# A change to a kernel

A Trainium2 kernel in raw Bass. Each change is traced through the code before it is run; then its result is given, and at the end why.

## The inputs

From the reference program:

~~~python
D_MODEL = 1024
BATCH = 1
SEQ = 256
DEPTH = 2
EPS = 1e-5
HEAD_DIM = 64
SSD_HEADS = 8
SSD_WIDTH = SSD_HEADS * HEAD_DIM
SSD_GROUPS = 2
SSD_STATE = 128
SSD_CHUNK = 128
CONV_K = 4
XBC_WIDTH = SSD_WIDTH + 2 * SSD_GROUPS * SSD_STATE
MOBA_HEADS = 4
MOBA_WIDTH = MOBA_HEADS * HEAD_DIM
MOBA_BLOCK = 256
MOBA_TOPK = 3
MOBA_QBLOCK = 64
SWA_HEADS = 4
SWA_KV_HEADS = 2
SWA_WIDTH = SWA_HEADS * HEAD_DIM
SWA_KV_WIDTH = SWA_KV_HEADS * HEAD_DIM
SWA_WINDOW = 128
SWA_BLOCK = 128
MIX_WIDTH = SSD_WIDTH + MOBA_WIDTH + SWA_WIDTH
N_IN = SSD_WIDTH + XBC_WIDTH + SSD_HEADS + 3 * MOBA_WIDTH + SWA_WIDTH + 2 * SWA_KV_WIDTH
PEER_HEADS = 8
PEER_TOPK = 16
PEER_NKEYS = 128
PEER_EXPERTS = PEER_NKEYS * PEER_NKEYS
PEER_DKEY = 256
PEER_HALF = PEER_DKEY // 2
PEER_CHUNK = 128
NSA_HEADS = 8
NSA_HEAD_DIM = 64
NSA_KV_HEADS = 2
NSA_GROUP = NSA_HEADS // NSA_KV_HEADS
NSA_WIDTH = NSA_HEADS * NSA_HEAD_DIM
KV_WIDTH = NSA_KV_HEADS * NSA_HEAD_DIM
CMP_LEN = 32
CMP_STRIDE = 16
def setup_inputs(seed=0):
    out = dict(first_inputs(seed))
    for name, value in second_inputs(seed + 1).items():
        if name != "x":
            out[name + "_2"] = value
    return out
def setup_inputs(seed=0):
    import zlib
    import numpy as np
    out = dict(_drawn_inputs(seed))
    spreads = {}
    factors = {'norm2_g': 2.884,
     'conv_b': 4.935,
     'ssd_norm_g': 3.953,
     'moba_norm_g': 4.514,
     'swa_sinks': 3.444,
     'swa_norm_g': 4.372,
     'ffn1_pre_g_2': 2.911,
     'ffn1_post_g_2': 3.714,
     'nsa_out_g_2': 3.427,
     'ret_gn_g_2': 6.096,
     'mix_post_g_2': 3.098,
     'xa_pre_g_2': 3.483,
     'xa_post_g_2': 3.343,
     'ffn2_pre_g_2': 5.3,
     'ffn2_post_g_2': 7.359}
    for name, (base, spread) in spreads.items():
        noise = np.random.default_rng([zlib.crc32(name.encode()), seed]).standard_normal(out[name].shape)
        drawn = base * np.exp(spread * noise) if base else spread * noise
        out[name] = __import__('jax').numpy.asarray(drawn.astype(out[name].dtype))
    for name, factor in factors.items():
        out[name] = (out[name] * factor).astype(out[name].dtype)
    return out
~~~

## The kernel

This version passes the check below. Parts that the changes do not touch are left out, as marked.

~~~python
from contextlib import ExitStack
import concourse.bass as bass
import numpy as np
from concourse import mybir
F32 = mybir.dt.float32
F32R = mybir.dt.float32r
BF16 = mybir.dt.bfloat16
U32 = mybir.dt.uint32
ALU = mybir.AluOpType
ACT = mybir.ActivationFunctionType
AX = mybir.AxisListType
P = 128
DEPTH = 2
D = 1024
T = 256
TT = T // P
KC = D // P
NBLK = 512
# ... lines 19 to 48 left out
R2 = dict(zip(["f1", "mix", "xa", "f2", "nsa", "ret", "end"], np.cumsum([0, D, D, D, D, 512, 512]).tolist()))
K2 = dict(zip(["f1", "mix", "xa", "mem", "f2", "pe", "w2", "end"], np.cumsum([0, 8, 8, 8, 8, 8, 32, 256]).tolist()))
# ... lines 51 to 64 left out
    def fill(self, name, n, bank=None, times=1, parts=0, of=None):
        for i in range(n):
            b = self.next if bank is None else bank + i
            if bank is None:
                self.next = (b + 1) % 8
            self.fills[name, i] = (b, self.count[b], self.fill_count[b])
            self.count[b] += times
            if parts:
                self.last_part[name, i] = of or name, i if parts == 1 else i // 2 * parts + parts - 1
            else:
                self.fill_count[b] += times
# ... lines 76 to 109 left out
    p.fill("wq", 8, parts=1)
    p.fill("s", 8)
    p.fill("eT", 2, bank=4)
    p.fill("acc", 4, bank=4)
    p.fill("U", 2, bank=0, times=TURNS, parts=1)
    p.fill("G", 2, bank=2, times=GROUPS)
    p.per_slot = len(p.tiles) // RING
    p.turns = len(p.parts) // 4 + TURNS
    p.turn_base = 0
    assert len(p.tiles) % RING == 0 and len(p.parts) % 4 == 0
    return p
def plan_second(first):
    p = Plan([DEPTH * c for c in first.count], 0)
    p.fill_base = [DEPTH * c for c in first.fill_count]
    for f in ("f1", "f2"):
        if f == "f2":
            for name, n in (("nin", 10), ("nint", 6), ("cw1", 4), ("nout", 4), ("xk", 4), ("xv", 4), ("xq", 4),
                            ("xo", 4)):
                p.parted(name, n)
            p.fill("nT", 4)
            p.fill("nin", 10, parts=1)
            p.fill("nint", 6, parts=2)
            p.fill("hid", 1, parts=4, of="cw1")
            p.fill("hidT", 1)
            p.fill("kc", 1)
            p.fill("cS", 1)
            p.fill("wS", NSA_H)
            p.fill("cPT", 1)
            p.fill("cO", 2)
            p.fill("wPT", NSA_H)
            p.fill("wO", 2)
            p.fill("lS", NSA_H)
            p.fill("rS", RH)
            p.fill("lPT", NSA_H)
            p.fill("lO", 2)
            p.fill("rO", 2)
            p.fill("oT", 4)
            p.fill("nout", 4, parts=2)
            p.fill("xT", 4)
            p.fill("xk", 4, parts=1)
            p.fill("xv", 4, parts=2)
            p.fill("xq", 4, parts=1)
            p.fill("xS", XH)
            p.fill("xPT", XH)
            p.fill("xO", XH)
            p.fill("xo", 4, parts=2)
        p.parted(f + "gu", FC)
        p.parted(f + "d", 12)
        p.fill(f + "T", 4)
        p.fill(f + "gu", FC, parts=1)
        p.fill(f + "d", 4, parts=6)
    p.turns = len(p.parts) // 4
    p.turn_base = DEPTH * first.turns
    assert len(p.parts) % 4 == 0
    return p
def expert_order():
    order = [(0, t, u) for t in range(AHEAD) for u in range(2)]
    for t in range(TURNS):
        if AHEAD + t < TURNS:
            order += [(0, AHEAD + t, u) for u in range(2)]
        order += [(1, t, u) for u in range(2)]
    return order
class At:
    def __init__(self, plan, l, banks_filled, banks_emptied, tiles_landed, tiles_used, ps, ring, part):
        self.plan, self.l, self.part = plan, l, part
        self.bf, self.be, self.tl, self.tu = banks_filled, banks_emptied, tiles_landed, tiles_used
        self.ps, self.ring = ps, ring
    def bank(self, name, i=0):
        return self.ps[:, self.plan.fills[name, i][0], :]
    def _use(self, name, i, it):
        b, n, _ = self.plan.fills[name, i]
        return b, self.l * self.plan.count[b] + it + (self.plan.bank_base[b] + n)
    def free(self, name, i=0, it=0):
        b, n = self._use(name, i, it)
        return self.be[b], n + 1
    def filled(self, name, i=0, it=0):
        if (name, i) in self.plan.last_part:
            return self.part(self.plan, self.l, *self.plan.last_part[name, i]).done()
        b, _, n = self.plan.fills[name, i]
        return self.bf[b], self.l * self.plan.fill_count[b] + it + (self.plan.fill_base[b] + n + 1)
    def emptied(self, name, i=0, it=0):
        b, n = self._use(name, i, it)
        return self.be[b], n + 2
# ... lines 193 to 242 left out
def two_mixers_and_peer_then_nsa_retention_memory(nc, a, out, gates_dram, mem_dram):
# ... lines 244 to 246 left out
    with ctx:
# ... lines 248 to 267 left out
        colp = sb("colp", K2["end"])
# ... lines 269 to 283 left out
        def S(name):
            if name not in signals:
                signals[name] = sem(name)
            return signals[name]
        def expert_part(l, it, n):
            return Part(l * first.turns + it + (first.turns - TURNS), n, piece_sems)
        def part(plan, l, name, i, after=0):
# ... lines 291 to 364 left out
        memT2 = (parts_at("memT_upper", [P, KC, T], work_at),
# ... lines 366 to 387 left out
        cPad = view(mod, R2["end"] + 484, 512)
# ... lines 389 to 406 left out
        def _(sp):
# ... lines 408 to 416 left out
            with sp.Fori(0, DEPTH) as l:
                k = at(first, l)
                for (name, i), n in first.tiles.items():
# ... lines 420 to 423 left out
                    sp.sem_inc(S("held"), 1)
# ... lines 425 to 427 left out
                sp.sem_inc(S("held"), 1)
                load_raw(first, l, a["parts1"])
                def spill(n):
                    for j in range(2):
                        sp.wait_ge(*k.emptied("G", j, 2 * n + 1))
# ... lines 433 to 462 left out
        def _(g):
            for b in range(8):
                g.sem_inc(banks_emptied[b], 1)
            for s in range(RING):
                g.sem_inc(tiles_used[s], 1)
            g.sem_inc(S("first_done"), 1)
            g.sem_inc(S("second_done"), 1)
            g.sem_inc(lower_ready, RAW)
            g.sem_inc(upper_used, SPLIT)
            g.sem_inc(parts_done, SPLIT)
            for b in range(2):
                g.sem_inc(gates_spilled[b], 16)
# ... lines 475 to 483 left out
        def _(pe):
            mm = nc.tensor.matmul
            def transposes(k, name, src, signal, value):
                for t in range(TT):
                    pe.wait_ge(S(signal), value + (t + 1))
                    pe.sem_inc(S("held"), 1)
# ... lines 490 to 498 left out
            def scaled_transposes(k, name, value):
                for t in range(TT):
                    pe.wait_ge(S("diag"), value + (t + 1))
                    pe.sem_inc(S("held"), 1)
                    for i in range(4):
                        if t == 0:
                            pe.wait_ge(*k.free(name, i))
                        for e in range(2):
                            c = 2 * i + e
                            m = mm(k.bank(name, i)[:, (2 * e + t) * P:(2 * e + t + 1) * P],
                                   x[:, t, c * P:(c + 1) * P], diag[:, t, :], start=True, stop=True,
                                   skip_group_check=True)
                        if t == TT - 1:
                            m.then_inc(k.fill_sem(name, i), 1)
            def wait_for_half(fresh, half, c):
                k, name, signal, value = fresh
                if half == 0:
                    pe.wait_ge(S(signal), value + (c // 2 + 1))
                else:
                    pe.wait_ge(*k.emptied(name, c // 2))
            def halves_of(p_, c):
                return (w[:, p_.r % SPLIT, :].rearrange("p (c n) -> p c n", c=c) for w in (upper, lower))
            def by_feature(p_, bank, src, fresh=None):
                up, lo = halves_of(p_, KC)
                pe.wait_ge(*p_.upper())
                for e in range(2):
                    for n in range(2):
                        for c in range(KC):
                            if fresh and e == 0 and c % 2 == 0:
                                wait_for_half(fresh, n, c)
                            s_ = src[n] if fresh else src[1 - n]
# ... lines 530 to 538 left out
            def parts_by_feature(k, l, name, i, src=hT2, fresh=None):
                pe.wait_ge(*k.free(name, i))
                by_feature(part(k.plan, l, name, i), k.bank(name, i), src, fresh if i == 0 else None)
            def parts_by_token(k, l, name, tile, fill, tiles=2, chunks=KC, cols=NBLK, src=hT2, fresh=None):
                for t in range(TT):
                    pe.wait_ge(*k.free(name, fill + t))
                for i in range(tiles):
                    p_ = part(k.plan, l, name, tile + i)
                    up, lo = halves_of(p_, 4)
                    mine = range(4 * i, min(4 * i + 4, chunks))
                    pe.wait_ge(*p_.upper())
                    for t in range(TT):
                        for n in range(2):
                            for c in mine:
                                if fresh and t == 0 and c % 2 == 0:
                                    wait_for_half(fresh, n, c)
                                s_ = src[n] if fresh else src[1 - n]
                                m = mm(k.bank(name, fill + t)[:, 0:cols], s_[:, c, t * P:(t + 1) * P],
                                       up[:, c - 4 * i, 0:cols], start=(n == 0 and c == 0), stop=False,
                                       skip_group_check=True)
                    m.then_inc(upper_used, 1)
                    pe.wait_ge(*p_.lower())
                    for t in range(TT):
                        for c in mine:
                            m = mm(k.bank(name, fill + t)[:, 0:cols], src[0][:, c, t * P:(t + 1) * P],
                                   lo[:, c - 4 * i, 0:cols], start=False, stop=(c == chunks - 1),
                                   skip_group_check=True)
                    m.then_inc(parts_done, 1)
# ... lines 567 to 583 left out
            with pe.Fori(0, DEPTH) as l:
                k = at(first, l)
                for i in range(12):
# ... lines 587 to 592 left out
                    if i == 0:
                        pe.wait_ge(S("mod_bias"), l * 16 + 16)
                        pe.sem_inc(S("held"), 1)
# ... lines 596 to 602 left out
                parts_by_token(k, l, "win", 0, 0, src=hT1, fresh=(k, "hT", "upper1", l * 12))
                for i in range(8):
                    parts_by_feature(k, l, "winf", i, src=hT1)
                parts_by_token(k, l, "wint", 0, 0, cols=392, src=hT1)
                pe.wait_ge(*k.emptied("winf", 4))
                pe.wait_ge(*k.emptied("winf", 5))
# ... lines 609 to 611 left out
                pe.wait_ge(*k.emptied("winf", 6))
                pe.wait_ge(*k.emptied("winf", 7))
# ... lines 614 to 634 left out
                pe.wait_ge(*k.emptied("wint", 0))
                pe.wait_ge(*k.emptied("wint", 1))
                for i in range(ATT_H):
                    pe.wait_ge(*k.emptied("mPT", i))
# ... lines 639 to 646 left out
                for i in range(ATT_H):
                    pe.wait_ge(*k.emptied("sPT", i))
# ... lines 649 to 678 left out
                parts_by_token(k, l, "wout", 0, 0, src=hT1, fresh=(k, "yT", "upper1", l * 12 + 4))
                parts_by_token(k, l, "wout", 2, 2, src=hT1)
                transposes(k, "h2T", h, "h2", l * TT)
                for i in range(8):
                    parts_by_feature(k, l, "wq", i, src=hT1, fresh=(k, "h2T", "upper1", l * 12 + 8))
                for i in range(8):
                    pe.wait_ge(*k.emptied("wq", i))
# ... lines 686 to 753 left out
            with pe.Fori(0, DEPTH) as l:
                k = at(second, l)
                def ffn(f, n):
                    scaled_transposes(k, f + "T", (l * 4 + n) * TT)
                    for i in range(FC):
                        parts_by_feature(k, l, f + "gu", i, fresh=(k, f + "T", "upper_gain", (l * 4 + n) * 4))
                    for i in range(FC - 8, FC):
                        pe.wait_ge(*k.emptied(f + "gu", i))
                    for nb in range(2):
                        parts_by_token(k, l, f + "d", 6 * nb, 2 * nb, tiles=6, chunks=FC, src=hid2)
                ffn("f1", 0)
                scaled_transposes(k, "nT", (l * 4 + 1) * TT)
                for i in range(10):
                    parts_by_feature(k, l, "nin", i, fresh=(k, "nT", "upper_gain", (l * 4 + 1) * 4))
                parts_by_token(k, l, "nint", 0, 0)
                parts_by_token(k, l, "nint", 2, 2)
                parts_by_token(k, l, "nint", 4, 4, cols=280)
# ... lines 771 to 788 left out
                pe.wait_ge(*k.emptied("hid"))
                pe.sem_inc(S("held"), 1)
# ... lines 791 to 795 left out
                pe.wait_ge(*k.emptied("hidT"))
                w2 = colp[:, K2["w2"]:K2["end"]].rearrange("p (s k d) -> p s k d", s=2, k=2)
# ... lines 798 to 808 left out
                pe.wait_ge(*k.emptied("kc"))
# ... lines 810 to 820 left out
                for i in range(8, 10):
                    pe.wait_ge(*k.emptied("nin", i))
                for i in range(6):
                    pe.wait_ge(*k.emptied("nint", i))
# ... lines 825 to 828 left out
                def all_values(name, exp_signal, c0):
# ... lines 830 to 834 left out
                    for i in range(NSA_H):
                        pe.wait_ge(*k.emptied(name + "PT", i))
                        c = c0 + (i // 4) * HD
                        m = three_blocks(k.bank(name + "O", 0)[:, i * HD:(i + 1) * HD],
                                         k.bank(name + "O", 1)[:, i * HD:(i + 1) * HD], PT[:, i, :],
                                         vt2[:, 0, c:c + HD], vt2[:, 1, c:c + HD])
                    pe.drain().then_inc(k.fill_sem(name + "O", 0), 1)
                    pe.drain().then_inc(k.fill_sem(name + "O", 1), 1)
                all_scores("wS", 2)
                pe.wait_ge(S("cprob"), l + 1)
                pe.wait_ge(*k.free("cPT"))
                for j in range(4):
                    m = nc.tensor.transpose(k.bank("cPT")[:, j * P:(j + 1) * P], cPad[:, j * P:(j + 1) * P], ident)
                m.then_inc(k.fill_sem("cPT"), 1)
                pe.wait_ge(*k.emptied("cPT"))
                for t in range(TT):
                    pe.wait_ge(*k.free("cO", t))
                    for g_ in range(2):
                        m = mm(k.bank("cO", t)[:, g_ * T:(g_ + 1) * T], cPT[:, (2 * t + g_) * P:(2 * t + g_ + 1) * P],
                               vcbd[:, g_, :, :].rearrange("p r d -> p (r d)"), start=True, stop=True,
                               skip_group_check=True)
                    m.then_inc(k.fill_sem("cO", t), 1)
                all_values("w", "wexp", 2 * HD)
                all_scores("lS", 0)
                for i in range(RH):
                    pe.wait_ge(*k.free("rS", i))
                    b = k.bank("rS", i)
                    mm(b[:, 0:T], kr[:, i, 0:P], qr[:, i, :], start=True, stop=True, skip_group_check=True)
                    mm(b[:, T:3 * P], kr[:, i, P:T], qr[:, i, P:T], start=True, stop=True, skip_group_check=True)\
                        .then_inc(k.fill_sem("rS", i), 1)
                all_values("l", "lexp", 0)
                pe.wait_ge(*k.free("rO", 0))
                pe.wait_ge(*k.free("rO", 1))
                for i in range(RH):
                    pe.wait_ge(*k.emptied("rS", i))
                    c = slice(i * P, (i + 1) * P)
                    three_blocks(k.bank("rO", 0)[:, c], k.bank("rO", 1)[:, c], rS[:, i, :], vr[:, 0, c], vr[:, 1, c])
                pe.drain().then_inc(k.fill_sem("rO", 0), 1)
                pe.drain().then_inc(k.fill_sem("rO", 1), 1)
# ... lines 874 to 889 stand in the diff
                for i in range(XH):
                    pe.wait_ge(*k.emptied("xq", i))
                    pe.wait_ge(*k.free("xS", i))
                    for t in range(TT):
                        for c in range(2):
                            m = mm(k.bank("xS", i)[:, t * T:(t + 1) * T], qx[:, 2 * i + c, t * P:(t + 1) * P],
                                   kx[:, 2 * i + c, :], start=(c == 0), stop=(c == 1), skip_group_check=True)
                    m.then_inc(k.fill_sem("xS", i), 1)
                for i in range(XH):
                    pe.wait_ge(S("xprob"), l * XH + (i + 1))
                    pe.wait_ge(*k.free("xPT", i))
                    for j in range(4):
                        m = nc.tensor.transpose(k.bank("xPT", i)[:, j * P:(j + 1) * P],
                                                Px[:, i, (j % 2) * T + (j // 2) * P:][:, 0:P], ident)
                    m.then_inc(k.fill_sem("xPT", i), 1)
                for i in range(XH):
                    pe.wait_ge(*k.emptied("xPT", i))
                    pe.wait_ge(*k.free("xO", i))
                    for e in range(2):
                        for c in range(2):
                            v0 = i * 2 * P + e * P
                            m = mm(k.bank("xO", i)[:, e * T:(e + 1) * T], vx[:, c, v0:v0 + P],
                                   PTx[:, i, c * T:(c + 1) * T], start=(c == 0), stop=(c == 1),
                                   skip_group_check=True)
                    m.then_inc(k.fill_sem("xO", i), 1)
                parts_by_token(k, l, "xo", 0, 0, fresh=(k, "xO", "upper2", l * 8 + 4))
                parts_by_token(k, l, "xo", 2, 2)
                ffn("f2", 3)
        @block.scalar
        def _(act):
            f = nc.scalar.activation
            def root(tag, value):
                act.wait_ge(S(tag + "_inv_var"), value)
                f(RS, RR, ACT.Sqrt).then_inc(S(tag + "_rstd"), 1)
            def square_sum(src, junk, col):
# ... lines 925 to 959 left out
            with act.Fori(0, DEPTH) as l:
# ... lines 961 to 979 left out
                def ahead(name, first_, n=1):
                    parts_ahead(first, l, name, first_, n)
# ... lines 982 to 984 left out
                for i in range(4):
                    act.wait_ge(*k.emptied("mT", i))
# ... lines 987 to 1043 left out
                for n, (layer, t, u) in enumerate(expert_order()):
# ... lines 1045 to 1054 left out
                    if n == 2 * AHEAD:
# ... lines 1056 to 1058 left out
                        act.dma_start(colp[:, 0:K2["end"]], a["col2"][0]).then_inc(S("col_in"), 16)
                act.wait_ge(S("fin_in"), l * 16 + 16)
                act.wait_ge(S("col_in"), l * 16 + 16)
            def rows(l, name, n, signal):
                act.dma_start(mod[:, R2[name]:R2[name] + n],
                              a["row2"][bass.ds(l, 1), R2[name]:R2[name] + n].broadcast_to([P, n]))\
# ... lines 1065 to 1076 left out
            act.dma_start(mod[:, R2["end"]:R2["end"] + 484], a["const2"][:, C2["cbias"]:C2["ret"]])\
                .then_inc(S("const2_in"), 16)
            with act.Fori(0, DEPTH) as l:
                k = at(second, l)
                def upper_gains(name, g0):
                    for i in range(4):
                        act.wait_ge(*k.filled(name, i))
                        act.sem_inc(S("held"), 1)
                        for c in (2 * i, 2 * i + 1):
                            m = f(hT_up[:, c, :], k.bank(name, i)[:, (c % 2) * T:(c % 2 + 1) * T], ACT.Copy,
                                  scale=colp[:, g0 + c:g0 + c + 1])
                        m.then_inc(S("upper_gain"), 1)
                def ahead(name, first_, n=1):
                    parts_ahead(second, l, name, first_, n)
                def before(n, t):
                    act.wait_ge(S("x_new"), (l * 4 + n) * TT + (t + 1))
                    square_sum(x[:, t, :], h[:, t, :], 4 + t)
                    deviation(2 + t, 4 + t, EPS2_COL)
                def after(n, name, i, factor):
                    if i == 2:
                        act.wait_ge(S("first_half"), (l * 4 + (n + 1)) * TT)
                        act.sem_inc(S("held"), 1)
# ... lines 1099 to 1102 left out
                for t in range(TT):
                    before(0, t)
# ... lines 1105 to 1107 left out
                act.sem_inc(S("held"), 1)
                def ffn(name, n):
                    upper_gains(name + "T", K2[name])
                    if name == "f1":
                        upper_part(part(second, l, "f1gu", 1))
                    else:
                        for i in range(4):
                            act.wait_ge(*k.emptied("f2T", i))
                        act.dma_start(colp[:, 0:K2["end"]],
                                      a["col2"][bass.ds(l + 1, 1)].rearrange("o p n -> p (o n)"))\
                            .then_inc(S("col_in"), 16)
                    for i in range(0, FC, 2):
                        ahead(name + "gu", i)
                        act.wait_ge(*k.filled(name + "gu", i))
                        if i >= 4:
                            act.wait_ge(*k.emptied(name + "gu", i - 3))
# ... lines 1124 to 1131 left out
                for t in range(TT):
                    before(1, t)
                upper_gains("nT", K2["mix"])
                for i in range(2):
                    ahead("nin", i)
                    take(k, "nin", i, qn[:, 2 * i:2 * i + 2, :], scale=HD ** -0.5)
                ahead("nin", 2, 2)
                for i in range(4, 10):
                    dst = (kk, qr, kr)[(i - 4) // 2]
                    c = 2 * (i % 2)
                    ahead("nin", i)
                    take(k, "nin", i, dst[:, c:c + 2, :])
                ahead("nint", 0, 4)
                for t in range(TT):
                    take(k, "nint", 2 + t, gr[:, t, :], ACT.Silu)
                ahead("nint", 4, 2)
                for t in range(TT):
                    act.wait_ge(*k.filled("nint", 4 + t))
                    f(stat(152 + 24 * t, 24), k.bank("nint", 4 + t)[:, 256:280], ACT.Sigmoid)
                    f(vt2[:, t, 0:256], k.bank("nint", 4 + t)[:, 0:256], ACT.Copy)\
                        .then_inc(k.empty_sem("nint", 4 + t), 1)
                ahead("cw1", 0, 4)
                act.wait_ge(*k.filled("hid"))
                f(hidc[0:30, :], k.bank("hid")[0:30, :], ACT.Silu).then_inc(k.empty_sem("hid"), 1)
                act.wait_ge(S("cmax"), l + 1)
                f(cS[:, :], cS[:, :], ACT.Exp).then_inc(S("cexp"), 1)
                softmax_exp(sA, NSA_H, 40, 56, "wmax", l + 1, "wexp")
                for i in range(NSA_H):
                    take(k, "wPT", i, PT[:, i, :], src=k.bank("wPT", i)[:, 0:384])
                softmax_exp(sA, NSA_H, 88, 104, "lmax", l + 1, "lexp")
                for i in range(NSA_H):
                    if i == 0:
                        act.wait_ge(*k.filled("wO", 1))
                    take(k, "lPT", i, PT[:, i, :], src=k.bank("lPT", i)[:, 0:384])
                root("two", l * 2 + 1)
                root("two", l * 2 + 2)
                upper_tokens(k, "oT", "upper2")
                for i in range(4):
# ... lines 1170 to 1185 stand in the diff
                for i in range(XH):
                    act.wait_ge(S("xmax"), l * XH + (i + 1))
                    for t in range(TT):
                        j = 2 * i + t
                        m = f(Px[:, i, t * T:(t + 1) * T], k.bank("xS", i)[:, t * T:(t + 1) * T], ACT.Exp,
                              bias=st[:, 272 + j:273 + j], accum_out=st[:, 280 + j:281 + j])
                    m.then_inc(k.empty_sem("xS", i), 1)
                for i in range(XH):
                    take(k, "xPT", i, PTx[:, i, :])
                upper_tokens(k, "xO", "upper2")
                for i in range(4):
                    if i % 2 == 0:
                        ahead("xo", i, 2)
                    after(2, "xo", i, 1.0)
                for t in range(TT):
                    before(3, t)
                rows(l + 1, "f1", 3 * D, "rows_in")
                rows(l + 1, "nsa", D, "rows_in")
                ffn("f2", 3)
        @block.vector
        def _(v):
            def mean_squares(parts, n):
                for j, (src, junk) in enumerate(parts):
                    v.tensor_tensor_reduce(out=junk, in0=src, in1=src, scale=1.0 / n[j], scalar=0.0, op0=ALU.mult,
                                           op1=ALU.add, accum_out=SS[:, j:j + 1])
            def rstd(tag, value, eps):
                v.drain()
                v.tensor_scalar(RR, SS, eps, None, ALU.add)
                v.drain()
                v.reciprocal(RR, RR).then_inc(S(tag + "_inv_var"), 1)
                v.wait_ge(S(tag + "_rstd"), value)
            def take(k, name, i, dst, src=None, scale=1.0):
                v.wait_ge(*k.filled(name, i))
                v.tensor_scalar(dst, k.bank(name, i) if src is None else src, scale, None, ALU.mult)\
                    .then_inc(k.empty_sem(name, i), 1)
            def masked_max(k, name, i, bias, buf, heads, top):
                v.wait_ge(*k.filled(name, i))
                v.sem_inc(S("held"), 1)
# ... lines 1224 to 1240 left out
            def lower_tokens(k, name, lower_, signal, before):
                for i in range(4):
                    v.wait_ge(S(signal), before + (i + 1))
# ... lines 1244 to 1253 left out
            with v.Fori(0, DEPTH) as l:
# ... lines 1255 to 1257 left out
                def normed(g0, value):
                    mean_squares([(x[:, t, :], h[:, t, :]) for t in range(TT)], [D] * TT)
                    rstd("one", value, EPS1)
                    for t in range(TT):
                        v.scalar_tensor_tensor(out=h[:, t, :], in0=x[:, t, :], scalar=RS[:, t:t + 1],
                                               in1=rowp[:, g0:g0 + D], op0=ALU.mult, op1=ALU.mult)
# ... lines 1264 to 1272 left out
                for i in range(12):
                    if i == RING:
                        v.wait_ge(S("par1_in"), l * 32 + 32)
                        v.wait_ge(S("x_in"), 16)
                        v.sem_inc(S("held"), 1)
# ... lines 1278 to 1293 left out
                for i in range(12):
                    v.wait_ge(*k.emptied("ada", i))
# ... lines 1296 to 1300 left out
                def ahead(name, first_, n=1):
                    parts_ahead(first, l, name, first_, n)
# ... lines 1303 to 1305 left out
                for i in range(4):
                    v.wait_ge(*k.emptied("winf", i))
# ... lines 1308 to 1405 left out
                for i in range(SSD_H):
                    v.wait_ge(*k.emptied("seg01" if i < 2 else "seg", i if i < 2 else i - 2))
# ... lines 1408 to 1421 left out
                parts = [(t, c0, n, g0) for c0, n, g0 in ((0, SSD_W, R1["ssd"]), (512, 256, R1["moba"]),
# ... lines 1423 to 1430 left out
                for j, (t, c0, n, g0) in enumerate(parts):
                    m = v.scalar_tensor_tensor(out=h[:, t, c0:c0 + n], in0=h[:, t, c0:c0 + n], scalar=RS[:, j:j + 1],
                                               in1=rowp[:, g0:g0 + n], op0=ALU.mult, op1=ALU.mult)
# ... lines 1434 to 1467 left out
                for i in range(8):
                    v.wait_ge(*k.emptied("s", i))
                v.sem_inc(S("held"), 1)
# ... lines 1471 to 1538 left out
                def gate_hidden(t, u):
                    if u == 0 and t % 2 == 0:
                        v.wait_ge(gates_landed[t // 2 % 2], l * (16 * TURNS // 4) + (16 * (t // 4) + 16))
                    v.wait_ge(*k.emptied("U", u, t))
# ... lines 1543 to 1567 left out
                    if n == 2 * AHEAD - 3:
                        gate_hidden(0, 0)
                        gate_hidden(0, 1)
                for t in range(TT):
                    for nb in range(2):
                        i = 2 * t + nb
                        v.wait_ge(*k.filled("acc", i))
                        v.tensor_tensor(tmpX[:, t, nb * NBLK:(nb + 1) * NBLK], k.bank("acc", i),
                                        mod[:, 5 * D + nb * NBLK:5 * D + (nb + 1) * NBLK], ALU.mult)\
                            .then_inc(k.empty_sem("acc", i), 1)
                    v.drain()
                    v.tensor_tensor(x[:, t, :], x[:, t, :], tmpX[:, t, :], ALU.add).then_inc(S("x_peer"), 1)
                v.drain().then_inc(S("first_done"), 1)
            v.wait_ge(S("fin_in"), 16 * DEPTH)
            for t in range(TT):
                v.wait_ge(S("deviation"), DEPTH * TT + (t + 1))
                v.reciprocal(RS[:, t:t + 1], RR[:, t:t + 1])
                v.drain()
                v.scalar_tensor_tensor(out=x[:, t, :], in0=x[:, t, :], scalar=RS[:, t:t + 1], in1=final_g,
                                       op0=ALU.mult, op1=ALU.mult).then_inc(S("x_new"), 1)
            with v.Fori(0, DEPTH) as l:
                k = at(second, l)
                def ahead(name, first_, n=1):
                    parts_ahead(second, l, name, first_, n)
                def lower_next(name, i):
                    lower_part(part(second, l, name, i))
                def reciprocal_of(n, value):
                    v.wait_ge(S("deviation"), l * 16 + (DEPTH * TT + TT + value))
                    v.reciprocal(RS[:, n:n + 1], RR[:, n:n + 1])
                def scaling(n, t):
                    reciprocal_of(2 + t, 4 * n + t + 1)
                    v.drain()
                    v.tensor_scalar(diag[:, t, :], ident, RS[:, 2 + t:3 + t], None, ALU.mult).then_inc(S("diag"), 1)
                def first_half(n, factor):
                    for t in range(TT):
# ... lines 1603 to 1609 stand in the diff
                            v.scalar_tensor_tensor(out=tmpX[:, t, c], in0=k.bank(name, 2 * nb + t),
                                                   scalar=RS[:, t:t + 1], in1=mod[:, g0:g0 + D][:, c], op0=ALU.mult,
                                                   op1=ALU.mult).then_inc(k.empty_sem(name, 2 * nb + t), 1)
                    def added(t):
# ... lines 1614 to 1619 stand in the diff
                    reciprocal_of(1, 4 * n + 4)
# ... lines 1621 to 1630 stand in the diff
                    for i in range(4):
                        v.wait_ge(S("upper_gain"), value + (i + 1))
                        v.sem_inc(S("held"), 1)
                        for c in (2 * i, 2 * i + 1):
                            m = v.scalar_tensor_tensor(out=hT2[1][:, c, :],
                                                       in0=k.bank(name, i)[:, (c % 2) * T:(c % 2 + 1) * T],
                                                       scalar=colp[:, g0 + c:g0 + c + 1],
                                                       in1=hT2[0][:, c, :].bitcast(F32), op0=ALU.mult,
                                                       op1=ALU.subtract)
                        m.then_inc(k.empty_sem(name, i), 1)
                def ffn(name, n):
                    gains(name + "T", K2[name], (l * 4 + n) * 4)
                    if name == "f1":
                        lower_next("f1gu", 1)
                        v.wait_ge(S("const2_in"), 48)
                        v.memset(cPad[:, :], 0.0)
                        v.memset(hidrep.rearrange("p k g n -> p (k g n)"), 0.0)
                    else:
                        ahead("xo", 3)
                    for i in range(0, FC, 2):
                        ahead(name + "gu", i, 2)
                        v.wait_ge(*k.emptied(name + "gu", i))
                        v.wait_ge(*k.filled(name + "gu", i + 1))
                        gate_, up_ = sgate[:, i // 2 % 2, :], k.bank(name + "gu", i + 1)
                        v.tensor_tensor(hid2[0][:, i:i + 2, :].rearrange("p c t -> p (c t)"), up_, gate_, ALU.mult)
                        v.tensor_tensor(gate_, up_, gate_, ALU.mult)
                        v.drain()
                        v.tensor_tensor(hid2[1][:, i:i + 2, :].rearrange("p c t -> p (c t)"), gate_,
                                        hid2[0][:, i:i + 2, :].bitcast(F32).rearrange("p c t -> p (c t)"),
                                        ALU.subtract).then_inc(k.empty_sem(name + "gu", i + 1), 1)
                    ahead(name + "d", 0, 8)
                    first_half(n, 0.5)
                    ahead(name + "d", 8, 2)
                    if name == "f2":
                        v.wait_ge(S("row_f2_in"), l * 16 + 16)
                        v.sem_inc(S("held"), 1)
                    post_norm(n, name + "d", R2[name])
                for t in range(TT):
                    scaling(0, t)
# ... lines 1670 to 1674 left out
                gains("nT", K2["mix"], l * 16 + 4)
# ... lines 1676 to 1685 left out
                for i in range(4, 12):
                    ahead(*(("nin", i) if i < 10 else ("nint", i - 10)))
                    four = [divmod(4 * (i - 4) + j, JP) for j in range(4)]
                    def position(s, j):
                        return (Z[:, 2 * s:2 * s + 2, 2 * j:2 * j + 16 * (NCMP - 1) + 1:16],
                                colp[:, K2["pe"] + s * JP + j:][:, 0:1],
# ... lines 1692 to 1715 left out
                for g_ in range(2):
                    for r_ in range(4):
                        m = v.tensor_scalar(vcbd[:, g_, r_, :], k.bank("kc")[:, P + g_ * HD:P + (g_ + 1) * HD],
                                            mod[:, R2["end"] + 480 + r_:][:, 0:1], None, ALU.mult)
                m.then_inc(k.empty_sem("kc"), 1)
                cb3 = mod[:, R2["end"]:R2["end"] + 240]
                cm3 = mod[:, R2["end"] + 240:R2["end"] + 480]
# ... lines 1723 to 1786 left out
                mean_squares([(onsa[:, t, :], tmpB[:, t, :]) for t in range(TT)], [512] * TT)
                rstd("two", l * 2 + 1, EPS2)
                for t in range(TT):
                    v.scalar_tensor_tensor(out=h[:, t, 0:512], in0=onsa[:, t, :], scalar=RS[:, t:t + 1],
                                           in1=mod[:, R2["nsa"]:R2["nsa"] + 512], op0=ALU.mult, op1=ALU.mult)
                for t in range(TT):
                    v.wait_ge(*k.filled("rO", t))
                    v.tensor_copy(h[:, t, 512:D], k.bank("rO", t)).then_inc(k.empty_sem("rO", t), 1)
                ro = [h[:, t, 512:D].rearrange("p (h d) -> p h d", d=P) for t in range(TT)]
                v.drain()
                for t in range(TT):
                    v.tensor_reduce(stat(248 + 4 * t, 4), ro[t], AX.X, ALU.add)
                v.drain()
                v.tensor_scalar(stat(248, 8), stat(248, 8), 1.0 / P, None, ALU.mult)
                v.drain()
                for t in range(TT):
                    v.tensor_tensor(ro[t], ro[t], column(stat(248 + 4 * t, 4), P), ALU.subtract)
                v.drain()
                for t in range(TT):
                    v.tensor_tensor(tmpB[:, t, :], h[:, t, 512:D], h[:, t, 512:D], ALU.mult)
                v.drain()
                for t in range(TT):
                    v.tensor_reduce(stat(256 + 4 * t, 4), tmpB[:, t, :].rearrange("p (h d) -> p h d", d=P), AX.X,
                                    ALU.add)
                v.drain()
                v.tensor_scalar(SS, stat(256, 8), 1.0 / P, None, ALU.mult)
                rstd("two", l * 2 + 2, EPS2)
                for t in range(TT):
                    v.tensor_tensor(ro[t], ro[t], column(RS[:, 4 * t:4 * t + 4], P), ALU.mult)
                v.drain()
                for t in range(TT):
                    v.tensor_tensor(h[:, t, 512:D], h[:, t, 512:D], mod[:, R2["ret"]:R2["ret"] + 512], ALU.mult)
                v.drain()
                for t in range(TT):
                    v.wait_ge(*k.emptied("nint", 2 + t))
# ... lines 1822 to 1830 stand in the diff
                                    ALU.mult)
                v.drain()
                for c in range(KC):
                    m = v.scalar_tensor_tensor(out=memT2[1][:, c, :], in0=memnT[:, c, :],
# ... lines 1835 to 1844 stand in the diff
                                    ALU.max)
                    v.drain()
                    v.tensor_scalar(stat(272 + 2 * i, 2), stat(264 + 2 * i, 2), -1.0, None, ALU.mult)\
                        .then_inc(S("xmax"), 1)
                for i in range(XH):
                    v.wait_ge(*k.emptied("xS", i))
                    v.reciprocal(stat(288 + 2 * i, 2), stat(280 + 2 * i, 2))
                    v.drain()
                    for t in range(TT):
                        p_ = Px[:, i, t * T:(t + 1) * T]
                        m = v.tensor_scalar(p_, p_, stat(288 + 2 * i + t, 1), None, ALU.mult)
                    m.then_inc(S("xprob"), 1)
                lower_tokens(k, "xO", hT2[1], "upper2", l * 8 + 4)
                ahead("xo", 0, 2)
                first_half(2, 1.0)
                post_norm(2, "xo", R2["xa"])
                ahead("xo", 2)
                ffn("f2", 3)
                v.drain().then_inc(S("second_done"), 1)
def constants_first():
    i = np.arange(P)
    s, t = i[:, None], i[None, :]
    c = np.zeros((P, C_END), np.float32)
    c[:, C_ID:C_STRICT] = s == t
    c[:, C_STRICT:C_KEEP] = s > t
    c[:, C_KEEP:C_CAUS] = np.concatenate([s <= t, s < P + t, s <= t], 1)
    ok = s >= t
    c[:, C_CAUS:C_CAUS + 384] = np.where(np.concatenate([ok, s >= t - P, ok], 1), 0.0, NEG)
    c[:, C_BAND:C_BAND + 384] = np.where(np.concatenate([ok, t > s, ok], 1), 0.0, NEG)
    c[:, C_IOTA:C_END] = t
    return c
def constants_second():
    i = np.arange(P)
    q, key = i[:, None], i[None, :]
    c = np.zeros((P, C2["end"]), np.float32)
# ... lines 1880 to 1968 left out
~~~

## The check

Each version is built for the chip and then run in the instruction-level simulator with its race detector on. The run must end, and the outputs must be finite and agree with the reference within bounds. A version can fail by a data race, a semaphore race, a deadlock, NaN or inf, wrong values, a read of memory that it has not written, or a refusal by the build. The simulator fills memory that was never written with NaN and refuses most reads of bytes that still belong to an earlier tile. The race detector takes semaphore waits and drains, with what follows from them, as order. Queue order serves between TensorE's matmuls and transposes, except in the row-tile case below; on another engine it does not order a compute instruction's write after an earlier compute instruction's read, whatever the distance. It also counts as data races, when nothing orders them, two engines on one PSUM bank and 32-partition quadrant, reads included; two matmuls from different row tiles of one tiling mode into one bank and quadrant; and two Pool instructions in which different Q7 cores both read or both write the same 16 partitions, the cores being counted from each operand's start partition. A wait on an engine's compute instruction covers its earlier compute instructions. Most reads of SBUF or PSUM bytes last written under another tensor's name are refused, padding included.

## Change 1, to the kernel above

~~~diff
--- before.py
+++ after.py
@@ -874,16 +874,14 @@
                 transposes(k, "oT", h, "ocat", l * TT)
                 parts_by_token(k, l, "nout", 0, 0, fresh=(k, "oT", "upper2", l * 8))
                 parts_by_token(k, l, "nout", 2, 2)
-                scaled_transposes(k, "xT", (l * 4 + 2) * TT)
                 pe.wait_ge(S("memT"), l + 1)
                 for i in range(4):
                     parts_by_feature(k, l, "xk", i, src=memT2)
-                for i in (0, 2):
-                    parts_by_token(k, l, "xv", i, i, src=memT2)
+                parts_by_token(k, l, "xv", 0, 0, src=memT2)
+                scaled_transposes(k, "xT", (l * 4 + 2) * TT)
+                parts_by_token(k, l, "xv", 2, 2, src=memT2)
                 for i in range(4):
-                    pe.wait_ge(*k.emptied("xT", i))
-                for i in range(4):
-                    parts_by_feature(k, l, "xq", i)
+                    parts_by_feature(k, l, "xq", i, fresh=(k, "xT", "upper_gain", (l * 4 + 2) * 4))
                 for i in range(4):
                     pe.wait_ge(*k.emptied("xk", i))
                     pe.wait_ge(*k.emptied("xv", i))
@@ -1170,16 +1168,17 @@
                     if i % 2 == 0:
                         ahead("nout", i, 2)
                     after(1, "nout", i, 1.0)
-                for t in range(TT):
-                    before(2, t)
-                upper_gains("xT", K2["xa"])
                 for i in range(4):
                     ahead("xk", i)
                     take(k, "xk", i, kx[:, 2 * i:2 * i + 2, :])
+                    if i < TT:
+                        before(2, i)
                 for i in range(4):
                     if i % 2 == 0:
                         ahead("xv", i, 2)
                     take(k, "xv", i, vx[:, i % 2, (i // 2) * NBLK:(i // 2 + 1) * NBLK])
+                    if i == 1:
+                        upper_gains("xT", K2["xa"])
                 for i in range(4):
                     ahead("xq", i)
                     take(k, "xq", i, qx[:, 2 * i:2 * i + 2, :], scale=(2 * P) ** -0.5)
@@ -1603,7 +1602,7 @@
                         v.wait_ge(S("square"), l * 24 + (DEPTH * TT + TT + 6 * n + 3 + t))
                         m = v.tensor_scalar(SS[:, 6 + t:7 + t], SS[:, t:t + 1], EPS2, factor ** -2, ALU.add, ALU.mult)\
                             .then_inc(S("first_half"), 1)
-                def post_norm(n, name, g0):
+                def post_norm(n, name, g0, next_part=None):
                     def normed(t):
                         for nb in range(2):
                             c = slice(nb * NBLK, (nb + 1) * NBLK)
@@ -1614,6 +1613,7 @@
                         v.tensor_tensor(x[:, t, :], x[:, t, :], tmpX[:, t, :], ALU.add).then_inc(S("x_new"), 1)
                     for i in range(4):
                         v.wait_ge(*k.filled(name, i))
+                        v.sem_inc(S("held"), 1)
                     reciprocal_of(0, 4 * n + 3)
                     v.drain()
                     normed(0)
@@ -1621,10 +1621,15 @@
                     v.drain()
                     added(0)
                     normed(1)
-                    if n < 3:
+                    if next_part:
+                        ahead(next_part, 0)
+                    elif n < 3:
                         scaling(n + 1, 0)
                     v.drain()
                     added(1)
+                    if next_part:
+                        scaling(n + 1, 0)
+                        ahead(next_part, 1)
                     if n < 3:
                         scaling(n + 1, 1)
                 def gains(name, g0, value):
@@ -1822,9 +1827,6 @@
                     v.tensor_tensor(h[:, t, 512:D], h[:, t, 512:D], gr[:, t, :], ALU.mult).then_inc(S("ocat"), 1)
                 lower_tokens(k, "oT", hT2[1], "upper2", l * 8)
                 ahead("nout", 0, 2)
-                first_half(1, 1.0)
-                post_norm(1, "nout", R2["mix"])
-                ahead("nout", 2)
                 v.wait_ge(S("mem_back"), 16)
                 for c in range(KC):
                     v.tensor_scalar(memT2[0][:, c, :], memnT[:, c, :], colp[:, K2["mem"] + c:K2["mem"] + c + 1], None,
@@ -1835,10 +1837,14 @@
                                                scalar=colp[:, K2["mem"] + c:K2["mem"] + c + 1],
                                                in1=memT2[0][:, c, :].bitcast(F32), op0=ALU.mult, op1=ALU.subtract)
                 m.then_inc(S("memT"), 1)
+                first_half(1, 1.0)
+                ahead("nout", 2, 2)
+                post_norm(1, "nout", R2["mix"], next_part="xk")
+                ahead("xk", 2, 2)
+                ahead("xv", 0, 2)
                 gains("xT", K2["xa"], l * 16 + 8)
-                ahead("nout", 3)
-                for name in ("xk", "xv", "xq"):
-                    ahead(name, 0, 4)
+                ahead("xv", 2, 2)
+                ahead("xq", 0, 4)
                 for i in range(XH):
                     v.wait_ge(*k.filled("xS", i))
                     v.tensor_reduce(stat(264 + 2 * i, 2), k.bank("xS", i).rearrange("p (t n) -> p t n", t=TT), AX.X,
~~~

### Trace

1. The diff, hunk by hunk.
- PE: the "xT" scaled transposes move from before "xk" to between "xv" 0/1 and "xv" 2/3. The four waits on emptied "xT" go, and "xq" gets `fresh=(k, "xT", "upper_gain", ...)`.
- ACT: `before(2, t)` moves into the "xk" loop after trips 0 and 1. `upper_gains("xT", ...)` moves after "xv" 1.
- DVE `post_norm`: a new parameter `next_part`, a `sem_inc(S("held"), 1)` after each fill wait, and `ahead` calls placed among `normed`, `added` and `scaling`.
- DVE main: `memT2` is written before `first_half(1)`. The `ahead` calls for nout, xk, xv and xq are regrouped around `gains("xT")`.
- No hunk touches `plan_second`.

2. Banks of the moved fills. `Plan.fill` gives each fill with `bank=None` the next bank, `self.next = (b + 1) % 8`, and records `self.count[b]` before `self.count[b] += times`. `plan_second` still reads, in order, `p.fill("nout", 4, parts=2)`, `p.fill("xT", 4)`, `p.fill("xk", 4, parts=1)`, `p.fill("xv", 4, parts=2)`, `p.fill("xq", 4, parts=1)`. Let xT 0 lie in bank b. Then, modulo 8:
- nout 0..3: b-4..b-1, that is b+4..b+7
- xT 0..3: b..b+3
- xk 0..3: b+4..b+7
- xv 0..3: b..b+3
- xq 0..3: b+4..b+7

So xv i shares a bank with xT i, and it stands one use later in the plan.

3. First moved PE item, the "xk" fills. Could they wait on something later in PE's stream? xk 0 waits `free("xk", 0)`, which is the emptying of nout 0 in bank b+4. `post_norm(1, "nout", ...)` does that in `normed(0)` for fills 0 and 2 and in `normed(1)` for 1 and 3. Both precede `ahead(next_part, 0)` in DVE's stream. PE has issued all nout matmuls by then, and `first_half` and the "x_new" path need only ACT and nout. On bank grounds, PE can enter xk. The `memT` wait is also met earlier now, because its increment precedes `first_half(1)`.

4. xk emptying on ACT. Trip 0 runs `take(k, "xk", 0, ...)` and then `before(2, 0)`, which waits x_new at (l*4+2)*2+1, or 5 for l = 0. The printed sources of x_new are two from the final norm before this loop and two per `post_norm`. After post_norm 0 and the two first ones the count is 4, and `added(0)` of post_norm 1 makes 5. That increment needs only nout, and in DVE order it follows `ahead("xk", 0)`. The body of `parts_ahead` is left out, so whether that call returns early is not settled here. Its counterpart on ACT comes in trip 0 as `ahead("xk", 0)` as well, and xk 0 on PE depends on neither scaling nor x_new. No cycle shows in this place.

5. Next PE line: `parts_by_token(k, l, "xv", 0, 0, src=memT2)`. Its opening is `for t in range(TT): pe.wait_ge(*k.free(name, fill + t))`, so PE waits on free("xv", 0) and then free("xv", 1). What value is that? `_use` gives l*count[b] + bank_base[b] + n, and `free` returns that plus 1. With xT 0 recorded at n = c, xv 0 is recorded at n = c+1 with `times=1`. For l = 0 and base B:
- emptied("xT", 0): banks_emptied[b] >= B+c+2
- free("xv", 0): banks_emptied[b] >= B+(c+1)+1 = B+c+2

The two are the same semaphore and value. Before xT 0 is emptied the count stands at B+c+1, which is the value free("xT", 0) asks for. PE therefore cannot start xv 0 until xT 0 has been emptied.

6. Who empties xT 0? `gains` does: it waits `S("upper_gain")` at value + (i+1) and ends with `.then_inc(k.empty_sem(name, i), 1)`. For i = 0 the wait is for 9, since value is l*16+8. "upper_gain" number 9 comes from ACT in `upper_gains("xT", ...)`, which first waits `k.filled("xT", 0)`. That fill is signalled by `m.then_inc(k.fill_sem(name, i), 1)` inside `scaled_transposes(k, "xT", ...)` at t == TT-1. In the new PE stream that call is the line after the xv 0 call. One PE queue runs its waits in order, so the transposes stay behind the blocked wait.

7. Could another increment carry banks_emptied[b] to B+c+2? The recorded counts are per bank and one use is emptied once. The remaining later uses of bank b (xv 0 and those after it) have to be filled by PE first. The initial `g.sem_inc(banks_emptied[b], 1)` is the common offset already in the "+1". Nothing printed supplies the missing one.

8. ACT closes a second arm of the cycle. `upper_gains("xT", ...)` now follows `if i == 1` in the xv loop, so ACT first does `take` of xv 0 and 1, which wait for fills that PE never reaches. Moving ACT's call alone would not matter: the xT fill itself is behind the PE wait. DVE, for its part, stops at the latest in `gains("xT", K2["xa"], l * 16 + 8)`, or earlier in `ahead("xv", 0, 2)`, depending on the left-out `parts_ahead`.

9. Does the pass through the old order explain why it worked? Formerly xT was transposed first, xk used the other four banks, and xv 0 met its free value once gains had emptied xT, while PE only needed xk in between. The plan's order and PE's order agreed. Now plan order is xT, xk, xv, and PE order is xk, xv 0/1, xT, xv 2/3. For xv 2 and 3 the order would still agree (xT 2 and 3 before them); xv 0 and 1 are the ones inverted.

10. The other new accesses, briefly. Is `memT2` written before `post_norm(1)` a race? Its upper view is placed at `work_at`, and what shares those bytes is left out, as is the placement of the lower half, so this cannot be decided. Dropping PE's waits on emptied "xT" is covered: `wait_for_half` waits upper_gain for c//2+1 in the pass with n = 0 and `emptied(name, c // 2)` in the pass with n = 1, both for `hT2`. `v.sem_inc(S("held"), 1)` in `post_norm` adds to a name used elsewhere as a bare increment; no printed wait reads it.

11. Weighing. The certain fault is the cycle in steps 5 to 7: PE waits in "xv" 0 for banks_emptied[b] that only the emptying of xT 0 raises, and that emptying needs PE's own later transposes. It holds in the first trip, l = 0, on every schedule. A race around the earlier `memT2` writes is possible but unshown. The forecast is a run that never gets past the first layer of the second block, with PE, ACT and DVE all waiting.

Verdict before the run: it deadlocks (chance of passing: 2 in 100).

### Result

The version deadlocked.

~~~text
DeadlockException: Deadlock detected!
simulate(): machine quiescent with 5 timeline(s) still parked — deadlock:
  Core 0: ACT waits for PE, PE waits for ACT.
  The program has branches, so an instruction said to be still to come may never run.
  Core 0: ACT is stuck at I-14530 (RegisterAlu, just before kernel.py:943): upper_used (Sem129) is 368 and must be >= 369. PE I-5923 (Matmult, kernel.py:530) adds 1 on each pass of its loop, and PE is stuck in that loop at I-9168; 107 more instructions would add to it.
  Core 0: PE is stuck at I-9168 (RegisterAlu, just before kernel.py:556): bank3_emptied (Sem111) is 102 and must be >= 103. ACT I-14101 (Activation, kernel.py:930) adds 1 on each pass of its loop, and ACT is stuck in that loop at I-14530; 20 more instructions would add to it.
  Core 0: SP is stuck at I-19932 (FusedRegOps, just before kernel.py:415): lower_ready (Sem130) is 372 and must be >= 373. DVE I-18075 (TensorTensor, kernel.py:1234) adds 1 on each pass of its loop, and DVE is stuck in that loop at I-19091; 107 more instructions would add to it.
  Core 0: DVE is stuck at I-19091 (EventSemaphore, just before kernel.py:1234): upper_ready (Sem128) is 368 and must be >= 369. ACT I-13625 (Activation, kernel.py:943) adds 1 on each pass of its loop, and ACT is stuck in that loop at I-14530; 107 more instructions would add to it.
  Core 0: PL is stuck at I-19649 (EventSemaphore): barrier_Pool_Activation_PE_DVE_SP_gather (Sem96) is 0 and must be >= 4. ACT I-19640 (Drain) would add 1, but comes 268 instructions after I-14530, where ACT is stuck; 3 more instructions would add to it.
~~~

## Trying a fix

Steps 5 to 7 found it: PE's bank3_emptied 102, needing 103, is the free wait of xv 0 behind xT 0. ACT and DVE wait two parts further. Planning xT after xv puts it in xk's banks, already emptied, and leaves xv those of nout.

~~~diff
--- before.py
+++ after.py
@@ -146,7 +146,7 @@
             p.fill("oT", 4)
             p.fill("nout", 4, parts=2)
-            p.fill("xT", 4)
             p.fill("xk", 4, parts=1)
             p.fill("xv", 4, parts=2)
+            p.fill("xT", 4)
             p.fill("xq", 4, parts=1)
             p.fill("xS", XH)
~~~

Per bank the plan now agrees with PE: xk then xT in four banks, nout, xv, xq in the other four, so xT and xv 2/3 may interleave. Totals per bank and the banks of xT, xq and later fills stay. ACT empties xk before upper_gains, so no new cycle shows. The remaining risk is the earlier memT2 write, whose bytes may be shared with work of post_norm or of earlier steps; its placement is left out. Chance of passing: 72 in 100.

The patched version passed the check.

The run passed, so the planned order per bank now agrees with PE's issue order; it was not run on a chip. The patch cures the fault and keeps every line of change 1. It gives up some freedom: for one, the "xT" transposes now need the "xk" fills emptied first. That bank 3 is the bank of xv 0, and that ACT and DVE wait for a part beyond it, rests on `FC` and `parts_ahead`, both left out, so each is likely.

## Why change 1 failed

The rule comes from `_use`, `free` and `emptied`: a bank's fills have to be issued in planned order, because `free` waits for count n + 1 and `emptied` for n + 2, so, for fills used once, the next fill's `free` is the earlier fill's `emptied`. Before change 1, PE issued "xT", "xk", "xv" in the order of `plan_second`, which protected these lines.

A chip would hang too (not run): the Trainium skill's page on debugging hangs lists unsatisfiable semaphore waits as a cause.

The trace in hindsight. The forecast of a deadlock was right, and steps 5 to 7 decided it. Step 4 has one false sentence: the x_new increment that makes 5 comes from `added(0)`, which in `post_norm` stands before `ahead(next_part, 0)`, not after it; `added(1)` is the one that follows that call. The verdict does not rest on it. The counts recompute: x_new 5, upper_gain 9 and B+c+2 all hold.

The message shows DVE stopped on upper_ready, so likely before the `gains` wait, in the place that step 8 allowed as "or earlier". ACT stopped on upper_used, so likely in `ahead("xv", 0, 2)`, before the `take` of xv 0 that step 8 names. Step 8 left only the place of DVE open; the body of `parts_ahead`, which would fix both, is left out.

Step 10 left the early `memT2` writes open because their placement is not printed. The patched version keeps those lines and raised no race, which settles it for the simulator only.

To carry over. When fills that take banks in rotation are issued in a new order, list each bank's uses in plan order and check that the issuing queue meets them in that order. If a later use comes first, its free wait needs an emptying that the same queue still has to make possible.
